# A change to a kernel

A Trainium2 kernel in Tile. Each change is traced through the code before it is run; then its result is given, and at the end why.

## The inputs

From the reference program:

~~~python
D_MODEL = 2048
BATCH = 1
SEQ = 256
DEPTH = 1
N_BRANCH = 4
BRANCH_WIDTH = 512
GLA_HEADS = 4
GLA_DK = 64
GLA_DV = 128
GLA_LOWRANK = 16
GLA_NORMALIZER = 16.0
GLA_CHUNK = 64
LRU_WIDTH = 512
LRU_BLOCKS = 4
LRU_BLOCK_DIM = LRU_WIDTH // LRU_BLOCKS
LRU_CONV = 4
LRU_C = 8.0
NSA_HEADS = 4
NSA_DH = 128
NSA_CMP_LEN = 32
NSA_CMP_STRIDE = 16
NSA_SEL_BLOCK = 64
NSA_SEL_TOPK = 16
NSA_WINDOW = 512
NSA_QBLOCK = 128
RWKV_HEADS = 8
RWKV_DH = 64
RWKV_WIDTH = RWKV_HEADS * RWKV_DH
RWKV_W_LORA = 96
RWKV_A_LORA = 96
RWKV_G_LORA = 256
RWKV_SPLITS = (RWKV_WIDTH, RWKV_WIDTH, RWKV_WIDTH, RWKV_W_LORA, RWKV_A_LORA, RWKV_G_LORA)
RWKV_IN = sum(RWKV_SPLITS)
NUM_BUCKETS = 32
MAX_DISTANCE = 128
D_FF = 5632
FFN_CONV = 3
IN_SPLITS = (
    GLA_HEADS * GLA_DK, GLA_HEADS * GLA_DK, GLA_HEADS * GLA_DV, GLA_HEADS * GLA_DV, GLA_LOWRANK,
    LRU_WIDTH, LRU_WIDTH,
    NSA_HEADS * NSA_DH, 6 * NSA_DH, 3 * NSA_HEADS,
    RWKV_IN,
    N_BRANCH * D_MODEL,
)
NEG_BIG = 1e9
~~~

The reference program's inputs, by name, type and shape:

~~~text
x: float32 [1, 256, 2048]
rel_bias: float32 [32, 4]
attn_norm: float32 [1, 2048]
ffn_norm: float32 [1, 2048]
w_in: float32 [1, 2048, 14044]
gla_w_gk: float32 [1, 16, 256]
gla_b_gk: float32 [1, 256]
gla_out_norm: float32 [1, 128]
lru_conv_w: float32 [1, 4, 512]
lru_conv_b: float32 [1, 512]
lru_w_a: float32 [1, 4, 128, 128]
lru_b_a: float32 [1, 512]
lru_w_i: float32 [1, 4, 128, 128]
lru_b_i: float32 [1, 512]
lru_lambda: float32 [1, 512]
nsa_cmp_pos: float32 [1, 32, 128]
nsa_cmp_k1: float32 [1, 4096, 128]
nsa_cmp_k2: float32 [1, 128, 128]
nsa_cmp_v1: float32 [1, 4096, 128]
nsa_cmp_v2: float32 [1, 128, 128]
nsa_q_norm: float32 [1, 128]
nsa_k_norm: float32 [1, 128]
rwkv_mu: float32 [1, 1984]
rwkv_w0: float32 [1, 512]
rwkv_w_lora: float32 [1, 96, 512]
rwkv_a0: float32 [1, 512]
rwkv_a_lora: float32 [1, 96, 512]
rwkv_g_lora: float32 [1, 256, 512]
rwkv_k_k: float32 [1, 512]
rwkv_k_a: float32 [1, 512]
rwkv_r_k: float32 [1, 8, 64]
rwkv_ln_w: float32 [1, 512]
rwkv_ln_b: float32 [1, 512]
w_branch: float32 [1, 4, 512, 2048]
w_out: float32 [1, 2048, 2048]
ffn_up: float32 [1, 2048, 11264]
ffn_conv_w: float32 [1, 3, 11264]
ffn_conv_b: float32 [1, 11264]
ffn_down: float32 [1, 5632, 2048]
~~~

## The kernel

This version passes the check below. Parts that the changes do not touch are left out, as marked.

~~~python
import math
from contextlib import contextmanager
import numpy as np
import concourse.bacc as bacc
import concourse.bass as bass
import concourse.tile as tile
from concourse import mybir
from concourse.bass_utils import run_bass_kernel_spmd
F32 = mybir.dt.float32
F32R = mybir.dt.float32r
U8 = mybir.dt.uint8
AF = mybir.ActivationFunctionType
ALU = mybir.AluOpType
MULT, ADD, SUB = ALU.mult, ALU.add, ALU.subtract
S = 256
D = 2048
P = 128
NB = 4
DFF = 5632
NEG = -1.0e30
C1 = -0.5 * math.exp(-0.5)
OFF = {}
_o = 0
for _n, _w in (
    ("gla_q", 256), ("gla_k", 256), ("gla_v", 512), ("gla_g", 512), ("gla_lr", 16),
    ("lru_x", 512), ("lru_g", 512), ("nsa_q", 512), ("kcmp", 128), ("vcmp", 128), ("kslc", 128),
    ("vslc", 128), ("kwin", 128), ("vwin", 128), ("gate", 12), ("rw_r", 512), ("rw_k", 512), ("rw_v", 512),
    ("rw_xw", 96), ("rw_xa", 96), ("rw_xg", 256), ("merge", 8192),
):
    OFF[_n] = (_o, _w)
    _o += _w
IN_TOTAL = _o
OFF["pad"] = (IN_TOTAL, 36)
FEAT_GROUPS = (
    ("r", ("rw_r",)),
    ("k", ("rw_k",)),
    ("misc", ("rw_xw", "gla_lr", "gate", "rw_xa", "pad", "rw_xg")),
    ("v", ("rw_v",)),
    ("lx", ("lru_x",)),
    ("lg", ("lru_g",)),
# ... lines 41 to 47 left out
WIDE = ("r", "gv", "nv")
FFN_PARTS = ((0, 8), (8, 15), (15, 22))
FEAT_W = {n: sum(OFF[m][1] for m in ms) for n, ms in FEAT_GROUPS}
PRM = {}
# ... lines 52 to 59 left out
NPRM = _o
CST = {}
# ... lines 62 to 68 left out
NCST = _o
def _t5_bucket(n):
    n = np.maximum(n, 0)
    nf = np.maximum(n, 1).astype(np.float32)
    large = 16 + (np.log(nf / np.float32(16)) / np.float32(math.log(128 / 16)) * np.float32(16)).astype(np.int32)
    large = np.minimum(large, 31)
    return np.where(n < 16, n, large)
def _constants():
    c = np.zeros((P, NCST), np.float32)
    def put(name, a, rows=slice(0, P)):
        o, w = CST[name]
        c[rows, o:o + w] = a
# ... lines 81 to 117 left out
def _chunks(w):
    k, n = w.shape
    b = 1024 // n
    return np.ascontiguousarray(w.reshape(k // (b * P), b, P, n).transpose(0, 2, 1, 3)).reshape(k // (b * P), P, b * n)
def _halves(w):
    return _chunks(np.concatenate([w[:, o:o + 256] for o in range(0, w.shape[1], 256)], 0))
# ... lines 124 to 140 left out
    def put(name, vec):
        o, w = PRM[name]
        prm[:, o:o + w] = np.reshape(vec, (w, P)).T
# ... lines 144 to 193 left out
class Kern:
    def __init__(self, tc, A, pools, probe=None):
        self.tc, self.nc, self.A = tc, tc.nc, A
        self.pools = pools
        self.probe = probe
        self.nt = 0
        self.flip = 0
    @contextmanager
    def at(self, band):
        tc = self.tc
        old = tc.cur_priority
        tc.cur_priority = self.bands.get(band, BAND[band])
        yield
        self.bands[band] = tc.cur_priority
        tc.cur_priority = old
    def sb(self, tag, shape, dt=F32, name=None):
        self.nt += 1
        return self.pools["m"].tile(list(shape), dt, tag=tag, bufs=BUFS[tag], name=f"{name or tag}_{self.nt}")
    def m4(self, name, a=4):
        t = self.sb("m4", [P, 1024], F32, name)
        return t.rearrange("p (a b) -> p a b", a=a)
    def ft(self, name, a=4):
        t = self.sb("ft", [P, 1024], F32, name)
        return t.rearrange("p (a b) -> p a b", a=a)
    def m2(self, name, a=2):
        t = self.sb("m2", [P, 512], F32, name)
        return t.rearrange("p (a b) -> p a b", a=a)
    def m1(self, name, a=4):
        t = self.sb("m1", [P, 256], F32, name)
        return t.rearrange("p (a b) -> p a b", a=a)
    def ps(self, name="mp"):
        self.nt += 1
        return self.pools["mp"].tile([P, 512], F32, tag="mp", name=f"{name}_{self.nt}")
    def sm(self, shape, name="sm"):
        self.nt += 1
        return self.pools["sm"].tile(list(shape), F32, tag=f"sm{self.nt}", bufs=1, name=f"{name}_{self.nt}")
    def col(self, name, j=0, n=1):
        o = PRM[name][0]
        return self.prm[:, o + j:o + j + n]
    def cst(self, name, rows=slice(0, P)):
        if name in self.plain:
            return self.plain[name]
        o, w = CST[name]
        return self.cstt[rows, o:o + w]
    def act(self, out, in_, func, scale=1.0, bias=0.0, **kw):
        return self.nc.scalar.activation(out, in_, func, bias=bias, scale=scale, **kw)
    def stt(self, out, in0, scalar, in1, op0, op1):
        return self.nc.vector.scalar_tensor_tensor(out, in0, scalar, in1, op0=op0, op1=op1)
    def tt(self, out, a, b, op, eng=None):
        return (eng or self.nc.vector).tensor_tensor(out, a, b, op=op)
    def ts(self, out, a, s1, s2, op0, op1=None, eng=None):
        if op1 is None:
            return (eng or self.nc.vector).tensor_scalar(out, a, s1, None, op0=op0)
        return (eng or self.nc.vector).tensor_scalar(out, a, s1, s2, op0=op0, op1=op1)
    def mm(self, out, lhsT, rhs, start=True, stop=True, **kw):
        return self.nc.tensor.matmul(out, lhsT, rhs, start=start, stop=stop, **kw)
    def stream(self, arr, c0, width, nblk):
        nc = self.nc
        nb, ns = 1024 // width, 512 // width
        for d in range(0, nblk, nb):
# ... lines 254 to 256 left out
            raw = self.pools["w"].tile([P, 1024], F32, tag="raw", bufs=BUFS["raw"], name=f"raw_{self.nt}")
# ... lines 258 to 269 left out
            for b in range(2):
                with self.at("split"):
                    self.nt += 1
                    wh = self.pools["w"].tile([P, 512], F32R, tag="wh", bufs=BUFS["wh"], name=f"wh_{self.nt}")
                    wl = self.pools["w"].tile([P, 512], F32R, tag="wl", bufs=BUFS["wl"], name=f"wl_{self.nt}")
                    rb = raw[:, b * 512:(b + 1) * 512]
                    nc.scalar.copy(wh, rb)
                    nc.vector.tensor_tensor(wl, rb, wh.bitcast(F32), op=SUB)
                for o in range(0, 512, width):
                    yield wh[:, o:o + width], wl[:, o:o + width]
    def acc(self):
        self.nt += 1
        t = self.pools["acc"].tile([P, 1024], F32, tag="acc", bufs=2, name=f"acc_{self.nt}")
        return t.rearrange("p (q h t) -> p q h t", q=2, h=2)
    def group_A(self, blocks, nblk, xk, cols=((0, 128), (128, 128)), tiles=None):
        ps = None
        if tiles is None:
            ps = self.acc()
            tiles = [ps[:, q] for q in range(2)]
        flat = [t.rearrange("p h t -> p (h t)") for t in tiles]
        with self.at("big"):
            for kk in range(nblk):
                wh, wl = next(blocks)
                x = xk(kk)
                for q, (o, w) in enumerate(cols):
                    m = self.mm(flat[q][0:w, :], wh[:, o:o + w], x.rearrange("p h t -> p (h t)"), start=(kk == 0), stop=False,
                                skip_group_check=True)
                    if self.pin:
                        self.tc.keep_in_program_order(m)
                        self.pin = False
                    self.mm(flat[q][0:w, 256:512], wl[:, o:o + w], x[:, 0, :], start=False, stop=(kk == nblk - 1),
                            skip_group_check=True)
        return ps
    def group_B(self, blocks, nblk, xk, width):
        v = self.acc().rearrange("p q h t -> p q (h t)")
        with self.at("big"):
            for kk in range(nblk):
                wh, wl = next(blocks)
                x = xk(kk)
                for tt in range(2):
                    ss = slice(tt * P, tt * P + P)
                    for pi, (a, b) in enumerate(((0, wh), (0, wl), (1, wh))):
                        self.mm(v[:, tt, 0:width], x[:, a, ss], b, start=(kk == 0 and pi == 0),
                                stop=(kk == nblk - 1 and pi == 2), skip_group_check=True)
        return v
    def fold(self, dst, ps, rows=P):
        self.nc.scalar.copy(dst, ps[0:rows, :, 0, :])
        self.tt(dst, dst, ps[0:rows, :, 1, :], ADD)
    def pair(self, tag, name):
        return self.sb(tag, [P, 2, 2, 256], F32R, name)
    def split(self, tag, src, name):
        hi, lo = (self.sb(tag, list(src.shape), F32R, name) for _ in range(2))
        self.nc.scalar.copy(hi, src)
        self.tt(lo, src, hi.bitcast(F32), SUB)
        return hi, lo
    def mm3(self, out, a, b, start=True, stop=True):
        for i, (x, y) in enumerate(((0, 0), (0, 1), (1, 0))):
            self.mm(out, a[x], b[y], start=(start and i == 0), stop=(stop and i == 2))
    def hilo(self, src, scale=1.0, names="x", tag="hh"):
        res = []
        for g in range(2):
            t, v = self.pair(tag, names), src[:, 2 * g:2 * g + 2, :]
            self.act(t[:, :, 0, :], v, AF.Copy, scale=scale)
            self.stt(t[:, :, 1, :], v, scale, t[:, :, 0, :].bitcast(F32), MULT, SUB)
            res.append(t)
        return res
    def norm_split(self, src, gname, k0, dst):
        for a in range(src.shape[1]):
            gn = self.col(gname, k0 + a)
            self.act(dst[:, a, 0, :], src[:, a, :], AF.Copy, scale=gn)
            self.stt(dst[:, a, 1, :], src[:, a, :], gn, dst[:, a, 0, :].bitcast(F32), MULT, SUB)
    def norm_sum(self, src, acc=None, sq=None):
        nc = self.nc
        sq = self.sb("th", [P, 4, 256], F32, "sq") if sq is None else sq
        self.act(sq, src, AF.Square)
        g = nc.gpsimd
        self.tt(sq[:, 0:2, :], sq[:, 0:2, :], sq[:, 2:4, :], ADD, g)
        red = self.m1("red", 1)[:, 0, :]
        self.tt(red, sq[:, 0, :], sq[:, 1, :], ADD, g)
        if acc is not None:
            self.tt(red, red, acc, ADD, g)
        return red
    def norm_fin(self, red, tok):
        nc = self.nc
        ps = self.ps("ss")
        with self.at("big"):
            self.mm(ps[:, 0:256], self.cst("ones"), red)
        rs = self.pools["c"].tile([P, 256], F32, tag="rs", bufs=1, name=f"rs_{self.nt}")
# ... lines 358 to 369 left out
    def scaled(self, t, ps, rows=P):
        self.fold(t, ps, rows)
        self.tt(t, t, self.rs4[0:rows, 0:t.shape[1], :], MULT)
    def feat(self, name, hk):
# ... lines 374 to 377 left out
        if name in ("lg", "gqk", "gg", "nkv", "nq"):
            F = self.ft(name)
        else:
            with self.at("evac"):
                F = self.sb("th", [P, 4, 256], F32, "F")
# ... lines 383 to 402 left out
    def setup(self):
        nc, A = self.nc, self.A
        self.bands = {}
        self.extras = []
        self.first = True
        self.loras = []
        self.pin = False
# ... lines 410 to 416 left out
        with self.at("load"):
            self.prm = c.tile([P, NPRM], F32, name="prm")
        xg, hl = [], []
        def piece(i):
            g, h = i // 2, i % 2
            if h == 0:
                xg.append(self.sb("mg", [P, 4, 256], F32, "xin"))
            hl.append(self.pair("hh", "h"))
            sl = slice(2 * h, 2 * h + 2)
            with self.at("load"):
                for n in ((0, 1), (1, 2)) if i == 0 else ((0, 2),):
                    nc.sync.dma_start(xg[g][:, 2 * h + n[0]:2 * h + n[1], :], A["xT"][:, 2 * i + n[0]:2 * i + n[1], :])
            with self.at("split"):
                self.norm_split(xg[g][:, sl, :], "attn_g", 2 * i, hl[i])
# ... lines 431 to 433 left out
        ones, eps = c.tile([P, P], F32, name="ones"), c.tile([P, 1], F32, name="eps")
        nc.gpsimd.memset(ones, 1.0)
        nc.gpsimd.memset(eps, 1e-6)
        self.plain = {"ones": ones, "eps6": eps}
        def consts():
            self.cstt = c.tile([P, NCST], F32, name="cstt")
            self.load_after(self.hl[7][0:1, 1, 1, 0:1], self.cstt, A["cst"])
        self.consts = consts
        return xg
    def shift_evac(self, dst, ps, mu0, n, rows=P):
        for j in range(n):
            m, om = self.col("mu", mu0 + j), self.omu[:, mu0 + j:mu0 + j + 1]
            self.act(dst[0:rows, j, :], ps[0:rows, j, :], AF.Identity, scale=om[0:rows])
            self.stt(dst[0:rows, j, 1:], ps[0:rows, j, :255], m[0:rows], dst[0:rows, j, 1:], MULT, ADD)
    def rwkv_in(self, name, ps):
# ... lines 449 to 457 left out
        elif name == "v":
            self.rw_v = self.ft("rw_v")
            self.shift_evac(self.rw_v, ps, 8, 4)
        else:
            self.pk = self.sb("pk", [P, 256], F32, "pk")
# ... lines 463 to 470 left out
    def load_after(self, dep, dst, src):
        d = dst[0:1]
        while len(d.shape) > 2:
            d = d[:, 0]
        with self.at("load"):
            self.nc.gpsimd.tensor_copy(d[:, 0:1], dep)
            self.nc.sync.dma_start(dst, src)
    def lora_load(self, name, dep):
        t = self.sb("mg", [P, 2, 512], F32, name)
        self.load_after(dep[0:1, 0, 0:1], t, self.A[name].rearrange("p (a n) -> p a n", a=2))
        self.loras.append(t)
    def masks_load(self, dep):
        c, nc = self.pools["c"], self.nc
        self.gm = c.tile([P, 7, P], U8, name="gm")
        self.hst = c.tile([P, 4, P], F32R, name="hst")
        gmf = self.m4("gmf", 8)[:, 0:7, :]
        hs = self.m2("hstf", 4)
        self.load_after(dep[0:1, 0, 0:1], gmf, self.A["gmask"].rearrange("p (l t) -> p l t", l=7))
        self.load_after(dep[0:1, 0, 0:1], hs, self.A["hst"].rearrange("p (j t) -> p j t", j=4))
        with self.at("mix"):
            nc.gpsimd.tensor_copy(self.gm, gmf)
            nc.vector.tensor_copy(self.hst, hs)
    def rwkv_lora(self):
        nc = self.nc
        lora, gl = self.loras
        hw0 = self.sm([P, 4], "hw0")
        self.ts(hw0, self.col("w0", 0, 4), 0.5, None, MULT)
        ha0 = self.sm([P, 4], "ha0")
        self.ts(ha0, self.col("a0", 0, 4), 0.5, None, MULT)
        tw = self.m1("tw", 1)
        self.act(tw[0:96, 0, :], self.pk[0:96, :], AF.Tanh)
        thw, tha = self.m4("thw"), self.m4("tha")
        f2 = lambda t: t.rearrange("p a t -> p (a t)")
        lora = [t.rearrange("p (a n) -> p a n", a=2) for t in self.split("mg", f2(lora), "lora")]
        for src, idx, bias, dst in ((tw, 0, hw0, thw), (self.rw_xa, 1, ha0, tha)):
            src = self.split("m1", src[0:96, 0, :], "ls")
            for jp in range(2):
                ps = self.ps("lora")
                for q in range(2):
                    j = 2 * jp + q
                    self.mm3(ps[:, q * 256:q * 256 + 256], [t[0:96, idx, j * 128:(j + 1) * 128] for t in lora], src)
                    self.act(dst[:, j, :], ps[:, q * 256:q * 256 + 256], AF.Tanh, scale=0.5, bias=bias[:, j:j + 1])
        self.rw_tha = tha
        lw = self.m4("lw")
        self.ts(lw, thw, C1, C1, MULT, ADD)
        b = self.m4("bcum")
        for j in range(4):
            nc.vector.tensor_tensor_scan(b[:, j, :], self.cst("rst"), lw[:, j, :], 0.0, op0=MULT, op1=ADD)
        self.ein, self.eneg = self.m4("ein"), self.m4("eneg")
        self.act(self.ein, b, AF.Exp)
        self.act(self.eneg, b, AF.Exp, scale=-1.0)
        sg = self.m2("sg")
        self.act(sg, self.rw_xg, AF.Tanh, scale=0.5)
        self.ts(sg, sg, 0.5, 0.5, MULT, ADD)
        gl = [t.rearrange("p (a n) -> p a n", a=2) for t in self.split("mg", f2(gl), "gl")]
        sg = [t.rearrange("p (a n) -> p a n", a=2) for t in self.split("m2", f2(sg), "sg")]
        self.rw_g = self.m4("rw_g")
        for jp in range(2):
            ps = self.ps("gl")
            for q in range(2):
                j = 2 * jp + q
                for kk in range(2):
                    self.mm3(ps[:, q * 256:q * 256 + 256], [t[:, kk, j * 128:(j + 1) * 128] for t in gl], [t[:, kk, :] for t in sg],
                             start=(kk == 0), stop=(kk == 1))
            nc.scalar.copy(self.rw_g[:, 2 * jp:2 * jp + 2, :], ps.rearrange("p (q t) -> p q t", q=2))
    def head_norm(self, sq4, sel, pre, post):
        nc = self.nc
        ps = self.ps("hn")
        for j in range(4):
            self.mm(ps[32 * j:32 * j + 32, 0:256], sel, sq4[:, j, :], tile_position=(0, 32 * j))
        st = self.m1("st", 1)[:, 0, :]
        pre(st, ps[:, 0:256])
        for t in range(2):
            nc.vector.reciprocal(st[:, t * P:(t + 1) * P], st[:, t * P:(t + 1) * P])
        ih = self.sb("m1", [P, 256], F32R, "ih")
        il = self.sb("m1", [P, 256], F32R, "il")
        nc.scalar.copy(ih, st)
        self.tt(il, st, ih.bitcast(F32), SUB)
        for jp in range(2):
            pb = self.ps("hb")
            for q in range(2):
                for n, v in enumerate((ih, il)):
                    self.mm(pb[:, q * 256:(q + 1) * 256], self.hst[:, 2 * jp + q, :], v, start=(n == 0), stop=(n == 1))
            post(jp, pb.rearrange("p (q t) -> p q t", q=2))
    def rwkv_kk(self):
        nc = self.nc
        hs = self.cst("hs")
        self.hs = hs
        kk = self.m4("kk")
        for j in range(4):
            nc.gpsimd.tensor_scalar(kk[:, j, :], self.rw_k[:, j, :], self.col("k_k", j), None, op0=MULT)
        sq = self.m4("kksq")
        self.act(sq, kk, AF.Square)
        def pre(out, ps):
            self.ts(out, ps, 1e-24, None, ALU.max)
            self.act(out, out, AF.Sqrt)
        def post(jp, pb):
            self.tt(kk[:, 2 * jp:2 * jp + 2, :], kk[:, 2 * jp:2 * jp + 2, :], pb, MULT)
        self.head_norm(sq, hs, pre, post)
        self.rw_kk = kk
        hka = self.sm([P, 4], "hka")
        self.ts(hka, self.col("k_a", 0, 4), 0.5, None, MULT)
        oka = self.sm([P, 4], "oka")
        self.ts(oka, hka, -1.0, 1.0, MULT, ADD)
        k2 = self.m4("k2")
        for j in range(4):
            self.act(k2[:, j, :], self.rw_tha[:, j, :], AF.Identity, scale=hka[:, j:j + 1], bias=oka[:, j:j + 1])
        self.tt(k2, k2, self.rw_k, MULT, nc.gpsimd)
        self.rw_k2 = k2
        bb = self.m4("bb")
        self.ts(bb, self.rw_tha, 0.5, 0.5, MULT, ADD)
        self.tt(bb, bb, kk, MULT)
        self.rw_b = bb
        rk = self.m4("rk")
        self.tt(rk, self.rw_r, k2, MULT, nc.gpsimd)
        self.rw_rk = rk
    def rwkv_ops(self, c):
        nc = self.nc
        cs = slice(c * 64, c * 64 + 64)
        v = lambda t: t[:, :, cs]
        T = {}
        ops = self.sb("ops", [P, 1280], F32, "ops")
        bk = ops[:, 0:768].rearrange("p (j a s) -> p j a s", j=4, a=3)
        ar = ops[:, 768:1280].rearrange("p (j a s) -> p j a s", j=4, a=2)
        self.tt(bk[:, :, 0, :], v(self.rw_b), v(self.eneg), MULT)
        self.tt(bk[:, :, 1, :], v(self.rw_k2), v(self.eneg), MULT)
        nc.scalar.copy(bk[64:128, :, 2, :], bk[64:128, :, 0, :])
        self.stt(ar[:, :, 0, 1:], self.rw_kk[:, :, c * 64 + 1:c * 64 + 64], -1.0, self.ein[:, :, c * 64:c * 64 + 63], MULT, MULT)
        self.act(ar[:, :, 0, 0:1], self.rw_kk[:, :, c * 64:c * 64 + 1], AF.Copy, scale=-1.0)
        self.tt(ar[:, :, 1, :], v(self.rw_r), v(self.ein), MULT)
        T["ar"], T["bk"] = ar, bk
        return T
    def flat(self, t):
        return t.rearrange("p j s -> p (j s)")
    def rwkv_blocks(self, Ts):
        nc = self.nc
        H = (slice(0, 64), slice(64, 128))
        n = self.m4("N", 16)
        nd = self.pools["d"].tile([16, P, 64], F32, name="n_rows")
        zd = self.pools["d"].tile([2, 2, 16, 2, 32, 16], F32, name="z_rows")
        for c in range(4):
            ar, bk = Ts[c]["ar"], Ts[c]["bk"]
            pv = self.ps("N")[:, 0:256].rearrange("p (j s) -> p j s", j=4)
            for j in range(4):
                for h in H:
                    self.mm(pv[h, j, :], ar[h, j, 0, :], bk[h, j, 0, :])
            sl = slice(4 * c, 4 * c + 4)
            self.tt(n[:, sl, :], pv, self.cst("mN").unsqueeze(1).broadcast_to([P, 4, 64]), MULT)
            nc.sync.dma_start(nd[sl].rearrange("u p s -> p u s"), n[:, sl, :])
        nb = self.sb("mg", [P, 32, 32], F32, "N32")
        zb = self.m2("Z32", 32)
        tmp = self.m1("ztmp", 1)[:, 0, :]
        nc.sync.dma_start(self.flat(zb), self.A["z0"])
        for hf in range(2):
            for q in range(2):
                o = 64 * hf + 32 * q
                nc.sync.dma_start(nb[o:o + 32], nd.rearrange("u (a t) s -> (u a) t s", a=2)[:, 32 * q:32 * q + 32, 32 * q:32 * q + 32])
        for k in range(31):
            r, w = 31 - k, min(k + 1, 16)
            t = tmp[:, 0:r * w].rearrange("p (r w) -> p r w", r=r)
            self.tt(t, nb[:, k + 1:, k:k + 1].broadcast_to([P, r, w]), zb[:, k:k + 1, 0:w].broadcast_to([P, r, w]), MULT, nc.gpsimd)
            self.tt(zb[:, k + 1:, 0:w], zb[:, k + 1:, 0:w], t, ADD, nc.gpsimd)
        y = self.m4("Zb", 16)
        nc.gpsimd.memset(y, 0.0)
        nc.sync.dma_start(zd.rearrange("f q u a t s -> (f q u a) t s"), zb)
        for a in range(2):
            for q in range(2):
                for hf in range(2):
                    o, c0 = 64 * a + 32 * q, 32 * q + 16 * hf
                    nc.sync.dma_start(y[o:o + 32, :, c0:c0 + 16], zd[hf, q, :, a].rearrange("u t s -> t u s"))
        self.rw_n, self.rw_zb = n, y
    def rwkv_corners(self):
        nc = self.nc
        n, y = self.rw_n, self.rw_zb
        z = self.m4("Z", 16)
        self.tc.keep_in_program_order(nc.vector.transpose(self.flat(z), self.flat(y)))
        ps1 = self.ps("P").rearrange("p (u s) -> p u s", u=16)
        pp = self.m2("pp", 16)
        lo, hi = slice(0, 32), slice(32, 64)
        for u in range(16):
            for o in (0, 64):
                self.mm(ps1[o:o + 32, u, :], n[o + 32:o + 64, u, lo], z[o + 32:o + 64, u, hi], tile_position=(o + 32, o))
        ps2 = self.ps("ZP").rearrange("p (u s) -> p u s", u=16)
        for o, eng in ((0, nc.scalar.copy), (64, nc.vector.tensor_copy)):
            r = slice(o, o + 32)
            eng(pp[r], ps1[r])
            for u in range(16):
                self.mm(ps2[r, u, :], y[r, u, lo], pp[r, u, :], tile_position=(o, o))
            eng(z[r, :, hi], ps2[r])
        self.rw_z = z
    def rwkv_pre(self, c, T):
        nc = self.nc
        ar, bk = T["ar"], T["bk"]
        cs = slice(c * 64, c * 64 + 64)
        H = (slice(0, 64), slice(64, 128))
        mt = self.sb("m4", [P, 2, 4, 128], F32, "mt")
        mask = self.cst("mM").unsqueeze(1).broadcast_to([P, 4, 128])
        for par in range(2):
            h = H[par]
            ps = self.ps("M")
            for j in range(4):
                self.mm(ps[:, j * 128:(j + 1) * 128], bk[h, j, par:par + 2, :].rearrange("p a b -> p (a b)"),
                        ar[h, j, :, :].rearrange("p a b -> p (a b)"))
            self.tt(mt[:, par], ps.rearrange("p (j t) -> p j t", j=4), mask, MULT)
        T["mt"] = mt
        T["z"], T["mt"] = self.rw_z[:, 4 * c:4 * c + 4, :], mt
        uv = self.sb("m2", [P, 4, 2, 64], F32, "uv")
        nc.gpsimd.memset(uv[0:64, :, 0, :], 0.0)
        nc.gpsimd.memset(uv[64:128, :, 1, :], 0.0)
        ps = self.ps("VT").rearrange("p (j a i) -> p j a i", j=4, a=2)
        idn = self.cst("ident")
        for j in range(4):
            self.mm(ps[64:128, j, 0, :], self.rw_v[0:64, j, cs], idn[0:64, 0:64])
            self.mm(ps[0:64, j, 1, :], self.rw_v[64:128, j, cs], idn[64:128, 64:128])
        nc.scalar.copy(uv[64:128, :, 0, :], ps[64:128, :, 0, :])
        nc.scalar.copy(uv[0:64, :, 1, :], ps[0:64, :, 1, :])
        T["uv"] = uv
        if c < 3:
            ec = self.rw_ec[:, :, c:c + 1]
            ht = self.sb("m4", [P, 4, 3, 64], F32, "ht")
            self.tt(ht[:, :, 0:2, :].rearrange("p j a s -> p j (a s)"), bk[:, :, 0:2, :].rearrange("p j a s -> p j (a s)"),
                    ec.broadcast_to([P, 4, 128]), MULT)
            nc.scalar.copy(ht[64:128, :, 2, :], ht[64:128, :, 0, :])
            tk = self.sb("m2", [P, 2, 4, 64], F32, "tk")
            for par in range(2):
                h = H[par]
                ps = self.ps("TK")[:, 0:256].rearrange("p (j d) -> p j d", j=4)
                for j in range(4):
                    nc.tensor.transpose(ps[:, j, :], ht[h, j, par:par + 2, :].rearrange("p a b -> p (a b)"), idn[h, h])
                nc.scalar.copy(tk[:, par], ps)
            T["tk"] = tk
        return T
    def rwkv_chain(self, c, T, st):
        nc = self.nc
        H = (slice(0, 64), slice(64, 128))
        ar, mt, z, uv = T["ar"], T["mt"], T["z"], T["uv"]
        g4 = lambda n: self.ps(n)[:, 0:256].rearrange("p (j s) -> p j s", j=4)
        ps = g4("G")
        for j in range(4):
            for par in range(2):
                h = H[par]
                self.mm(ps[h, j, :], mt[:, par, j, 0:64], uv[:, j, par, :], start=True, stop=(st is None))
                if st is not None:
                    self.mm(ps[h, j, :], ar[h, j, 0, :], st[h, j, :], start=False, stop=True)
        g = self.m1("G")
        nc.scalar.copy(g, ps)
        ps = g4("U")
        for j in range(4):
            for h in H:
                self.mm(ps[h, j, :], z[h, j, :], g[h, j, :])
        nc.vector.tensor_copy(uv[0:64, :, 0, :], ps[0:64])
        nc.scalar.copy(uv[64:128, :, 1, :], ps[64:128])
        new = None
        if c < 3:
            tk = T["tk"]
            ps = g4("S")
            for j in range(4):
                for par in range(2):
                    self.mm(ps[H[par], j, :], tk[:, par, j, :], uv[:, j, par, :])
            new = self.sb("st", [P, 4, 64], F32, "st")
            if st is None:
                nc.vector.tensor_copy(new, ps)
            else:
                sd = self.m1("sd")
                ec = self.rw_ec[:, :, c:c + 1]
                self.tt(sd, st, ec.broadcast_to([P, 4, 64]), MULT, nc.gpsimd)
                self.tt(new, sd, ps, ADD)
        ps = g4("Yo")
        for j in range(4):
            for par in range(2):
                h = H[par]
                self.mm(ps[h, j, :], uv[:, j, par, :], mt[:, par, j, 64:128], start=True, stop=(st is None))
                if st is not None:
                    self.mm(ps[h, j, :], st[h, j, :], ar[h, j, 1, :], start=False, stop=True)
        nc.scalar.copy(self.rw_y[:, :, c * 64:c * 64 + 64], ps)
        return new
    def rwkv_post(self):
        nc = self.nc
        y = self.rw_y
        bd = self.cst("bd1")
        yc = self.m4("yc")
        for jp in range(2):
            ps = self.ps("mean")
            sl = slice(2 * jp, 2 * jp + 2)
            self.mm(ps, bd, y[:, sl, :].rearrange("p a t -> p (a t)"))
            self.stt(yc[:, sl, :], ps.rearrange("p (q t) -> p q t", q=2), -1.0 / 64, y[:, sl, :], MULT, ADD)
        sq = self.m4("ysq")
        self.act(sq, yc, AF.Square)
        def pre(out, ps):
            self.act(out, ps, AF.Sqrt, scale=1.0 / 64, bias=self.cst("epsln"))
        def post(jp, pb):
            for q in range(2):
                j = 2 * jp + q
                self.stt(yc[:, j, :], yc[:, j, :], self.col("ln_w", j), pb[:, q, :], MULT, MULT)
        self.head_norm(sq, self.hs, pre, post)
        bon = self.m4("bon")
        for jp in range(2):
            ps = self.ps("bon")
            for q in range(2):
                j = 2 * jp + q
                bdr = self.sb("bdr", [P, P], F32, "bdr")
                nc.gpsimd.tensor_scalar(bdr, bd, self.col("r_k", j), None, op0=MULT)
                self.mm(ps[:, q * 256:(q + 1) * 256], bdr, self.rw_rk[:, j, :])
            sl = slice(2 * jp, 2 * jp + 2)
            self.tt(bon[:, sl, :], ps.rearrange("p (q t) -> p q t", q=2), self.rw_v[:, sl, :], MULT)
        for j in range(4):
            self.stt(yc[:, j, :], yc[:, j, :], self.col("ln_b", j), bon[:, j, :], ADD, ADD)
        self.tt(yc, yc, self.rw_g, MULT)
        return yc
    def rwkv_head(self):
        self.rwkv_kk()
        self.rw_ec = self.sm([P, 4, 4], "ec")
        self.nc.vector.tensor_copy(self.rw_ec, self.ein[:, :, 63:256:64])
        self.rw_T = [self.rwkv_ops(c) for c in range(4)]
        self.rwkv_blocks(self.rw_T)
    def rwkv(self):
        Ts = self.rw_T
        self.rw_y = self.m4("rw_y")
        self.rwkv_pre(0, Ts[0])
        st = None
        for c in range(4):
            if c < 3:
                self.rwkv_pre(c + 1, Ts[c + 1])
            st = self.rwkv_chain(c, Ts[c], st)
        return self.rwkv_post()
    def gelu2(self, out, x, tmp):
        self.act(tmp, x, AF.Square)
        self.ts(tmp, tmp, 0.044715, 1.0, MULT, ADD)
        self.tt(tmp, tmp, x, MULT)
        self.act(tmp, tmp, AF.Tanh, scale=math.sqrt(2.0 / math.pi))
        self.stt(out, tmp, 1.0, x, ADD, MULT)
    def lru_in(self, name, ps):
        if name == "lx":
            xc = self.ft("xc")
            for j in range(4):
                self.act(xc[:, j, :], ps[:, j, :], AF.Identity, scale=self.col("conv_w", 12 + j), bias=self.col("conv_b", j))
                for k in (2, 1, 0):
                    d = 3 - k
                    self.stt(xc[:, j, d:], ps[:, j, :S - d], self.col("conv_w", 4 * k + j), xc[:, j, d:], MULT, ADD)
            self.lr_xc = xc
        else:
            self.lr_g = ps
    def lru(self):
        nc = self.nc
        yh = lambda n: self.sb("yh", [P, 4, 256], F32, n)
        self.gelu2(self.lr_g, self.lr_g, yh("gtmp"))
        lam = self.col("lam", 0, 4)
        na, e, den = self.sm([P, 4]), self.sm([P, 4]), self.sm([P, 4])
        self.act(na, lam, AF.Abs)
        self.act(e, na, AF.Exp, scale=-1.0)
        self.ts(den, e, 2.0, None, ADD)
        nc.vector.reciprocal(den, den)
        s, s2, acc = self.sm([P, 4]), self.sm([P, 4]), self.sm([P, 4])
        self.tt(s, e, den, MULT)
        self.tt(s2, s, s, MULT)
        self.ts(acc, s2, 1.0 / 17, None, MULT)
        for n in range(7, 0, -1):
            self.stt(acc, acc, 1.0 / (2 * n + 1), s2, ADD, MULT)
        self.stt(acc, acc, 1.0, s, ADD, MULT)
        mn, hl, nhl = self.sm([P, 4]), self.sm([P, 4]), self.sm([P, 4])
        self.ts(mn, lam, 0.0, None, ALU.min)
        self.stt(hl, acc, -2.0, mn, MULT, ADD)
        self.ts(hl, hl, 4.0, None, MULT)
        self.ts(nhl, hl, -1.0, None, MULT)
        hba, hbi = self.sm([P, 4]), self.sm([P, 4])
        self.ts(hba, self.col("b_a", 0, 4), 0.5, None, MULT)
        self.ts(hbi, self.col("b_i", 0, 4), 0.5, None, MULT)
        wt = self.sb("yh", [P, 8, 128], F32, "lru_w")
        nc.gpsimd.dma_start(wt, self.A["lru_w"].rearrange("p (a n) -> p a n", a=8))
        xc = self.lr_xc
        a, th2, ti = self.m4("la"), self.m4("th2"), yh("ti")
        for gate in range(2):
            for jp in range(2):
                ps = self.ps("lg")
                for q in range(2):
                    j = 2 * jp + q
                    pq = ps[:, q * 256:(q + 1) * 256]
# ... lines 848 to 868 left out
    def gla_in(self, name, ps):
        nc = self.nc
        if name == "gqk":
            self.ts(ps[:, 0:2, :], ps[:, 0:2, :], 0.125, None, MULT)
            self.gl_qk = ps
        elif name == "gv":
            v = self.ft("glv", 2)
            for tt in range(2):
                self.act(v[:, tt, :], ps[:, tt, :], AF.Copy, scale=self.rtok[:, tt:tt + 1])
            self.gl_v = v
        else:
            self.gl_g = ps
    def gla_decay(self):
        nc = self.nc
        sw = self.m1("wgk", 1)
        nc.gpsimd.dma_start(sw[:, 0, :], self.A["sw2"][:, 256:512])
        ps = self.ps("gz")
        for j in range(2):
# ... lines 887 to 899 left out
    def gla(self):
        nc = self.nc
        H = (slice(0, 64), slice(64, 128))
# ... lines 903 to 905 left out
        self.stt(self.gl_g, t, 1.0, self.gl_g, ADD, MULT)
        st = [self.m2("gst", 4) for _ in range(2)]
        idb = self.cst("ident").unsqueeze(1).broadcast_to([P, 4, 128])
        def scores(Q, K):
            out = []
            for par in range(2):
                h = H[par]
                ps = self.ps("gs").rearrange("p (a t) -> p a t", a=4)
                for j in range(2):
                    for tl in range(2):
                        sl = slice(tl * 128, tl * 128 + 128)
                        self.mm(ps[:, 2 * j + tl, :], K[h, j, sl], Q[h, j, sl])
                out.append(ps)
            return out
        ps = scores(qk[:, 0:2, :], qk[:, 2:4, :])
        for par in range(2):
            self.tt(st[par], ps[par], idb, MULT)
        sx = self.m2("gsx", 4)
        for lv in range(8):
# ... lines 925 to 932 left out
            self.tt(qe[:, 0:2, :], qk[:, 0:2, :], e, MULT)
            self.tt(qe[:, 2:4, :], qk[:, 2:4, :], e, MULT, nc.gpsimd)
            if lv == 6:
                for par in range(2):
                    h = H[par]
                    ps = self.ps("gy")[0:64, 0:256].rearrange("p (a t) -> p a t", a=4)
                    for j in range(2):
                        for tl in range(2):
                            s0 = tl * 128
                            self.mm(ps[:, 2 * j + tl, :], qe[h, 2 + j, s0:s0 + 64], qe[h, j, s0 + 64:s0 + 128])
                    nc.vector.tensor_copy(st[par][0:64, :, 64:128], ps)
            elif lv < 6:
                ps = scores(qe[:, 0:2, :], qe[:, 2:4, :])
                mask = self.gm[:, lv:lv + 1, :].broadcast_to([P, 4, 128])
                for par in range(2):
                    nc.vector.copy_predicated(st[par], mask, ps[par])
            else:
                for par in range(2):
                    h = H[par]
                    ps = self.ps("gx")[:, 0:256].rearrange("p (j t) -> p j t", j=2)
                    for j in range(2):
                        self.mm(ps[:, j, :], qe[h, 2 + j, 0:128], qe[h, j, 128:256])
                    nc.scalar.copy(sx[:, 2 * par:2 * par + 2, :], ps)
        o = self.m4("go")
        v = self.gl_v
        for j in range(2):
            ps = self.ps("go")
            for par in range(2):
                hh = 2 * j + par
                vs = slice(hh * 128, hh * 128 + 128)
                pq = ps[:, par * 256:(par + 1) * 256]
                self.mm(pq[:, 0:128], v[:, 0, vs], st[par][:, 2 * j, :])
                self.mm(pq[:, 128:256], v[:, 0, vs], sx[:, 2 * par + j, :], start=True, stop=False)
                self.mm(pq[:, 128:256], v[:, 1, vs], st[par][:, 2 * j + 1, :], start=False, stop=True)
            nc.scalar.copy(o[:, 2 * j:2 * j + 2, :], ps.rearrange("p (q t) -> p q t", q=2))
        sq = self.m4("gosq")
        self.act(sq, o, AF.Square)
        hg = self.sm([P, 1], "hg")
        self.ts(hg, self.col("gla_g"), 0.5, None, MULT)
        def pre(out, ps):
            self.act(out, ps, AF.Sqrt, scale=1.0 / 128, bias=self.cst("eps6"))
        def post(jp, pb):
            sl = slice(2 * jp, 2 * jp + 2)
            self.tt(o[:, sl, :], o[:, sl, :], pb, MULT)
# ... lines 977 to 980 left out
    def nsa_bias(self):
        nc = self.nc
        oh = self.sb("m4", [P, 1024], F32, "oh")
        nc.gpsimd.dma_start(oh[0:33, 0:388], self.A["oh"])
        ps = self.ps("rb")
        self.mm(ps[0:4, 0:384], oh[0:33, 384:388], oh[0:33, 0:384])
        row = self.m2("row", 1)
        nc.vector.tensor_copy(row[0:4, 0, 0:384], ps[0:4, 0:384])
        dr = self.pools["d"].tile([4, 128, 384], F32, name="bias_rows")
        nc.gpsimd.dma_start(dr, row[0:4, :, 0:384].broadcast_to([4, 128, 384]))
        tz = self.m4("tz")
        src = bass.AP(tensor=dr.tensor, offset=dr.offset + 127, ap=[[383, 128], [128 * 384, 4], [1, 256]])
        nc.gpsimd.dma_start(tz, src)
        self.ns_tz = tz
        bc = self.sm([P, 2, 4, 15], "bc")
        nc.gpsimd.memset(bc, NEG)
        nc.vector.tensor_copy(bc[:, 0, :, 0:7], tz[:, :, 159:256:16])
        nc.vector.tensor_copy(bc[:, 1, :, :], tz[:, :, 31:256:16])
        self.ns_bc = bc
    def nsa_gates(self):
        g = self.sm([P, 2, 12], "gate")
        ps = self.ps("gt")
        for tt in range(2):
            self.nc.tensor.transpose(ps[:, tt * 124:tt * 124 + 124], self.pk[0:124, tt * 128:(tt + 1) * 128], self.cst("ident")[0:124, 0:124])
        for tt in range(2):
            self.act(g[:, tt, :], ps[:, tt * 124 + 112:tt * 124 + 124], AF.Tanh, scale=0.5)
        self.ts(g, g, 0.5, 0.5, MULT, ADD)
        self.ns_g = g
    def nsa_in(self, name, ps):
        nc = self.nc
        if name == "nkv":
            self.ns_kv = ps
        elif name == "nv":
            v = self.sb("xg", [P, 512], F32, "nv").rearrange("p (a t) -> p a t", a=2)
            for tt in range(2):
                self.act(v[:, tt, :], ps[:, tt, 0:256], AF.Copy, scale=self.rtok[:, tt:tt + 1])
            self.ns_v = v
        else:
            self.ns_q = ps
# ... lines 1020 to 1025 left out
        for tt in range(2):
# ... lines 1027 to 1035 left out
    def nsa_blocks(self):
        nc = self.nc
        kv = self.ns_kv
        ps = self.ps("c1")
        self.ns_c1 = ps
        def part(w, qr, X):
            with self.at("load"):
                self.nt += 1
                rv = self.pools["w"].tile([P, 8, 128], F32, tag="raw", bufs=BUFS["raw"], name=f"raw_{self.nt}")
                nc.sync.dma_start(rv, self.A["cmp1"][4 * w + qr].rearrange("p (l j) -> p l j", l=8))
            with self.at("mix"):
                for l in range(8):
                    a = l % 4
                    self.mm(ps[32 * a:32 * a + 15, 128 * w:128 * w + 128], X[:, 8 * qr + l, :], rv[:, l, :],
                            start=(qr == 0 and l < 4), stop=(qr == 3 and l >= 4), tile_position=(0, 32 * a))
            self.pin = True
        for w in range(2):
            X = self.m2("cx", 1)[:, 0, 0:480].rearrange("p (l n) -> p l n", l=32)
# ... lines 1054 to 1063 left out
    def nsa_compress(self):
# ... lines 1065 to 1067 left out
        for w in range(2):
            hid, tmp = self.sm([P, 15], "hid"), self.sm([P, 15], "hidt")
            part = self.sb("bdr", [P, P], F32, "c1p")
            nc.gpsimd.memset(part, 0.0)
            for a in range(4):
                r = slice(32 * a, 32 * a + 15)
                (nc.scalar.copy if a % 2 else nc.vector.tensor_copy)(part[r], self.ns_c1[r, 128 * w:128 * w + 128])
            ph = self.ps("c1s")
            self.mm(ph[:, 0:15], part, self.cst("sel4"))
            nc.scalar.copy(hid, ph[:, 0:15])
            self.gelu2(hid, hid, tmp)
            self.ts(hid, hid, 0.5, None, MULT)
            res.append(hid)
        sw = self.m1("cw2", 2)
        nc.gpsimd.dma_start(sw, self.A["sw2"][:, 0:256].rearrange("p (a n) -> p a n", a=2))
        ps = self.ps("c2")
        self.mm(ps[:, 0:15], sw[:, 0, :], res[0])
# ... lines 1085 to 1087 left out
        vc = self.sm([P, 128], "vc")
        nc.scalar.copy(vc[0:15, :], ps[0:15, 128:256])
        self.ns_vc = vc
        sq = self.m2("ksq")
# ... lines 1092 to 1111 left out
    def nsa(self):
        nc = self.nc
        q, rq, kn, kc, vc, v, tz = self.ns_q, self.ns_rq, self.ns_kn, self.ns_kc, self.ns_vc, self.ns_v, self.ns_tz
        AX = mybir.AxisListType.X
        y = self.m4("nsy")
        idn = self.cst("ident")
        vs, ks = self.split("ops", v, "v"), self.split("ops", kn, "kn")
        ps = self.ps("nc").rearrange("p (a n) -> p a n", n=64)
        lc = self.sm([P, 8, 15], "lc")
        for tt in range(2):
# ... lines 1122 to 1135 left out
        for tt in range(2):
            L = 128 * (tt + 1)
# ... lines 1138 to 1156 left out
            for h in range(4):
                for a in range(2):
                    nc.gpsimd.tensor_scalar(pts[h][:, a, :], pts[h][:, a, :], ws[:, h, 1 + a:2 + a], None, op0=MULT)
            srcs = [(None, 0)] + [(a, s) for a in range(2) for s in range(tt + 1)]
            po = self.ps("no")
            for n, (a, st) in enumerate(srcs):
                pp = self.ps("ptp").rearrange("p (h t) -> p h t", h=4)
                rows = 15 if a is None else 128
                for h in range(4):
                    src = lt[:, h, :] if a is None else pts[h][:, a, st * 128:(st + 1) * 128]
                    nc.tensor.transpose(pp[0:rows, h, :], src, idn)
                if a is None:
                    pT = self.m2("pT", 4)
                    nc.scalar.copy(pT[0:rows], pp[0:rows])
                    self.mm(po, vc[0:15, :], pT[0:rows].rearrange("p h t -> p (h t)"), start=(n == 0), stop=False)
                else:
                    cs = slice(a * 128, (a + 1) * 128)
                    self.mm3(po, [t[:, st, cs] for t in vs], self.split("m2", pp.rearrange("p h t -> p (h t)"), "pT"),
                             start=False, stop=(n == len(srcs) - 1))
            nc.vector.tensor_copy(y[:, :, tt * 128:(tt + 1) * 128], po.rearrange("p (h t) -> p h t", h=4))
        return y
    def gates(self, th, h, blocks, hk):
        ps = self.group_A(blocks, 16, hk)
        with self.at("evac"):
            t = th[:, 2 * h:2 * h + 2, :]
            self.scaled(t, ps)
            self.act(t, t, AF.Tanh, scale=0.5)
    def branch(self, n, cg, h, yk, th, first):
        ps = self.group_A(self.stream(self.A["w_branch"], (4 * n + cg) * 2 + h, 256, 4), 4, yk)
        with self.at("evac"):
# ... lines 1187 to 1192 left out
            else:
                b = self.sb("fd", [P, 2, 256], F32, "b")
                self.fold(b, ps)
                self.stt(t, t, 1.0, b, ADD, MULT)
                self.tt(m, m, t, ADD, self.nc.gpsimd)
    def tick(self, most=0):
        if len(self.pending) > most:
            self.pending.pop(0)()
    def pairs(self, hl):
        return lambda kk: hl[kk // 2][:, kk % 2]
    def full(self, out):
# ... lines 1204 to 1206 left out
        def feats(names, fn):
            for n in names:
                ps = self.feat(n, hk)
                if n == "r":
                    def norm(ps=ps, fn=fn):
                        with self.at("evac"):
                            red = None
                            for g in range(4):
                                red = self.norm_sum(xg[g], red, xg[g])
                            self.norm_fin(red, True)
                            fn("r", ps)
                        self.lora_load("lora", self.rw_r)
# ... lines 1219 to 1247 left out
        feats(("v",), self.rwkv_in)
        merge(1, y, True, self.rwkv_corners)
        with self.at("mix"):
            y = self.hilo(self.rwkv(), names="yd", tag="yh")
# ... lines 1252 to 1277 left out
        with self.at("evac"):
            self.prm2 = self.sb("xg", [P, 88, 4], F32, "prm2")
            nc.gpsimd.dma_start(self.prm2, self.A["prm2"].rearrange("p (a b) -> p a b", b=4))
            red = None
        blocks = self.stream(self.A["w_out"], 0, 256, 128)
        for og in range(4):
            with self.at("evac"):
                xr = self.sb("mg", [P, 4, 256], F32, "xres")
                nc.gpsimd.dma_start(xr, self.A["xT"][:, 4 * og:4 * og + 4, :])
                x2.append(xr)
            for h in range(2):
# ... lines 1289 to 1340 left out
BAND = {"load": 0, "split": 1_000_000, "evac": 2_000_000, "mix": 3_000_000, "big": 4_000_000}
BUFS = {"raw": 5, "wh": 6, "wl": 6, "hh": 8, "m4": 8, "fd": 1, "ft": 3, "mg": 4, "yh": 2, "ops": 4, "m2": 4, "m1": 4, "st": 2, "bdr": 3,
        "pk": 1, "xa": 1, "xg": 1, "th": 2}
def open_pools(tc, stack):
    e = stack.enter_context
    return {
        "c": e(tc.tile_pool(name="c", bufs=1)),
        "sm": e(tc.tile_pool(name="sm", bufs=1)),
        "w": e(tc.tile_pool(name="w", bufs=1)),
        "m": e(tc.tile_pool(name="m", bufs=1)),
        "mp": e(tc.tile_pool(name="mp", bufs=4, space=bass.MemoryType.PSUM)),
        "acc": e(tc.tile_pool(name="acc", bufs=2, space=bass.MemoryType.PSUM)),
        "d": e(tc.tile_pool(name="d", bufs=1, space=bass.MemoryType.DRAM)),
    }
def kernel(**inputs):
    from contextlib import ExitStack
    arrays = _layout({k: np.asarray(v) for k, v in inputs.items()})
    nc = bacc.Bacc("TRN2", target_bir_lowering=False, num_devices=1)
    A = {n: nc.dram_tensor("in_" + n, a.shape, mybir.dt.from_np(a.dtype), kind="ExternalInput").ap() for n, a in arrays.items()}
    out = nc.dram_tensor("out", (P, 16, S), F32, kind="ExternalOutput").ap()
    with tile.TileContext(nc, schedule_with_timeline_sim=True) as tc, ExitStack() as stack:
        Kern(tc, A, open_pools(tc, stack)).full(out)
    r = run_bass_kernel_spmd(nc, [{"in_" + n: a for n, a in arrays.items()}], core_ids=[0])
    o = np.asarray(r.results[0]["out"])
    return np.ascontiguousarray(o.transpose(2, 1, 0).reshape(1, S, D))
~~~

## The check

Each version is built for the chip and then run in the instruction-level simulator with its race detector on. The run must end, and the outputs must be finite and agree with the reference within bounds. A version can fail by a data race, a semaphore race, a deadlock, NaN or inf, wrong values, a read of memory that it has not written, or a refusal by the build. The simulator fills memory that was never written with NaN and refuses most reads of bytes that still belong to an earlier tile. Tile gives a tile its slot at its first write; tiles of one tag take their slots in the order in which the code first writes them, while other ready work may be reordered; a deadlock over slots is found when the kernel is built.

## Change 1, to the kernel above

~~~diff
--- before.py
+++ after.py
@@ -675,8 +675,6 @@
         T["mt"] = mt
         T["z"], T["mt"] = self.rw_z[:, 4 * c:4 * c + 4, :], mt
         uv = self.sb("m2", [P, 4, 2, 64], F32, "uv")
-        nc.gpsimd.memset(uv[0:64, :, 0, :], 0.0)
-        nc.gpsimd.memset(uv[64:128, :, 1, :], 0.0)
         ps = self.ps("VT").rearrange("p (j a i) -> p j a i", j=4, a=2)
         idn = self.cst("ident")
         for j in range(4):
@@ -708,8 +706,8 @@
         ps = g4("G")
         for j in range(4):
             for par in range(2):
-                h = H[par]
-                self.mm(ps[h, j, :], mt[:, par, j, 0:64], uv[:, j, par, :], start=True, stop=(st is None))
+                h, o = H[par], H[1 - par]
+                self.mm(ps[h, j, :], mt[o, par, j, 0:64], uv[o, j, par, :], start=True, stop=(st is None))
                 if st is not None:
                     self.mm(ps[h, j, :], ar[h, j, 0, :], st[h, j, :], start=False, stop=True)
         g = self.m1("G")
~~~

### Trace

1. The diff by hunk.
- Hunk 1, `rwkv_pre`: removes two GpSimd memsets on `uv` (tag `m2`, 4 slots, shape [128, 4, 2, 64]), regions `[0:64, :, 0, :]` and `[64:128, :, 1, :]`.
- Hunk 2, `rwkv_chain`: the first G matmul now reads `mt[o, par, j, 0:64]` and `uv[o, j, par, :]` with `o = H[1 - par]`, so K falls from 128 to 64. The output `ps[h, j, :]`, one `mp` PSUM tile of one bank, is unchanged.

2. Does G still read the bytes that the memsets wrote? `uv` is filled by `nc.scalar.copy(uv[64:128, :, 0, :], ...)` and `nc.scalar.copy(uv[0:64, :, 1, :], ...)`.
- par=0: o = 64:128, and the read is `uv[64:128, j, 0, :]`, written by the first copy.
- par=1: o = 0:64, and the read is `uv[0:64, j, 1, :]`, written by the second copy.
- `mt[:, par]` is written on all 128 partitions by the masked `tt`.
Both new reads fall on written bytes.

3. Do other readers need the zeros? The S matmul reads `uv[:, j, par, :]` and the Yo matmul reads the same, all 128 partitions. Both follow `nc.vector.tensor_copy(uv[0:64, :, 0, :], ps[0:64])` and `nc.scalar.copy(uv[64:128, :, 1, :], ps[64:128])`. These cover exactly the two regions for all j, at every c from 0 to 3. No unwritten read is left.

4. Is the sum the same? The dropped rows are partitions h, where `uv` held zero, so their products added nothing. The arithmetic is unchanged.

5. Which waits leave with the memsets? G no longer waits on GpSimd. The first write of `uv` becomes the scalar copy after VT, later than before and still ahead of the first write of `tk` in code order. A slot held for a shorter time in the same tag order adds no cycle over the four `m2` slots.

6. Are the new operands legal? lhsT [64, 64] and rhs [64, 64] both start at partition 64 (par=0) or 0 (par=1). The output starts at 0 or 64. The tiles are (row 64, col 0) and (row 0, col 64). The Trainium skill, "TensorE: Matmul & The Clock Gate", allows starts at 0/32/64/96, with the row taken from the operands and the column from the output. The VT matmuls already use these two positions. The build has no ground for refusal here.

7. G at c=0, `st is None`. Each matmul has start and stop set.
- j=0, par=0: row 64, output partitions 0:64, columns 0:64.
- j=0, par=1: row 0, output partitions 64:128.
- j=3 repeats this on columns 192:256.
Row tile 64 writes only quadrants 0-1, and row tile 0 only quadrants 2-3. The two row tiles never share a bank × quadrant in this trip.

8. G at c=1, and likewise c=2 and c=3, where `st` exists. For j=0, par=0:
- A: `mt[64:128, 0, 0, 0:64]`, row tile 64, start=True, into `ps[0:64, 0, :]`.
- B: `self.mm(ps[h, j, :], ar[h, j, 0, :], st[h, j, :], start=False, stop=True)`, row tile 0, into the same `ps[0:64, 0, :]`.
For par=1, A is row tile 0 and B is row tile 64, both into `ps[64:128, 0, :]`. Each of the 8 pairs per chunk writes the same 64 columns of one bank × quadrant from different row tiles.

9. What orders A before B? Before the change A spanned all 128 rows and shared rows 0:63 with B. Now the row groups are disjoint. The TensorE page states that matmuls start and end in program order, but that different row groups run concurrently, about 4 ns apart. The Trainium skill, "PSUM — Partial Sum Buffer", states that different row tiles cannot access one bank at the same time, that software must synchronise them, and that such writes raised error 1004 at four or more fp32 columns. Here there are 64. Tile gives two TensorE instructions queue order only, which does not cover row tiles. B's waits on `st` and `ar` come from VectorE and ScalarE and say nothing of A's completion. No printed line separates the pair.

10. Remaining places. Written-bits: each start=True clears quadrants of h only, after the earlier group there has issued its last matmul, so the accumulation flags stay sound. The Yo pair keeps a full 128-row first matmul and is untouched. No space grows.

11. Weighing. Unwritten reads, values, slots and legality close in steps 2 to 6, and c=0 closes in step 7. The one fault is the unordered pair of row-tile writes into one PSUM bank × quadrant. It is present on every schedule from the G group of c=1 onward. The forecast is a PSUM bank conflict reported as a data race.

Verdict before the run: it fails with a data race (chance of passing: 17 in 100).

### Result

The version failed with a data race.

~~~text
PsumBankConflict: PSUM bank conflict (core 0): PE WRITE(G_449_3259) and the earlier PE WRITE(G_449_3259) both use PSUM bank 0, partitions 0-31, and nothing orders them: the earlier instruction is PE instruction #1298 and engine PE is only synchronized with PE instructions through #1284. PSUM collision: two Tensor Engine matmuls from different row tiles (stationary operands at SBUF partitions 64 and 0, tiling mode 64x64) write the same PSUM bank quadrant (partitions 0-63 and 0-63) without ordering. The PE array runs different row tiles of one tiling mode concurrently; on trn2 this is NRT error 1004 (PSUM_COLLISION) at 4 or more fp32 columns per matmul and silently wrong sums at 1-2 columns.
Prior Instruction I-3260 :  PE Matmult out=[dt.float32@G_449_3259_set:[[512, 64], [1, 64]]] in=[dt.float32@uv_428_3147_set+32768:[[512, 64], [1, 64]], dt.float32@mt_425_3134_set+65536:[[1024, 64], [1, 64]]] start_tensor_calc=True stop_tensor_calc=False tile_size=(64, 64) tile_position=(64, 0) 
Current Instruction I-3261 :  PE Matmult out=[dt.float32@G_449_3259_set:[[512, 64], [1, 64]]] in=[dt.float32@st_438_3206_set:[[256, 64], [1, 64]], dt.float32@ops_158_1045_set+768:[[1280, 64], [1, 64]]] start_tensor_calc=False stop_tensor_calc=True tile_size=(64, 64) tile_position=(0, 0) 
~~~

## Trying a fix

Steps 8 and 9 found it: I-3260, `mt` by `uv` at row tile 64, and I-3261, `ar` by `st` at row tile 0, both write `G_449`, partitions 0-63. A repair must give each product its own bank in `rwkv_chain`, then add them.

~~~diff
--- before.py
+++ after.py
@@ -705,12 +705,15 @@
         g4 = lambda n: self.ps(n)[:, 0:256].rearrange("p (j s) -> p j s", j=4)
         ps = g4("G")
+        pc = None if st is None else g4("Gs")
         for j in range(4):
             for par in range(2):
                 h, o = H[par], H[1 - par]
-                self.mm(ps[h, j, :], mt[o, par, j, 0:64], uv[o, j, par, :], start=True, stop=(st is None))
+                self.mm(ps[h, j, :], mt[o, par, j, 0:64], uv[o, j, par, :])
                 if st is not None:
-                    self.mm(ps[h, j, :], ar[h, j, 0, :], st[h, j, :], start=False, stop=True)
+                    self.mm(pc[h, j, :], ar[h, j, 0, :], st[h, j, :])
         g = self.m1("G")
         nc.scalar.copy(g, ps)
+        if pc is not None:
+            self.tt(g, g, pc, ADD)
         ps = g4("U")
         for j in range(4):
~~~

Within each PSUM tile, every quadrant now receives writes from one row tile only, and the sum is made in `g` with one PSUM input. G and Gs hold two of the four `mp` slots until `g` is read out; both wait only on earlier work, so no slot cycle is expected. The total of PSUM banks stays eight. The extra fp32 rounding should be small. The remaining risk is another tile holding `mp` slots or a row-tile conflict hidden so far. Chance of passing: 90 in 100.

The patched version passed the check.

The run confirms that the patch cures the fault and that the sums stay within bounds; the patched version was not run on a chip. The memsets stay out and G keeps K=64. The price is one more `mp` slot and one VectorE add per chunk with `st`. The try puts the end of the two slots too late: G's is free once the scalar copy has read it and Gs's once the add has, and neither waits until `g` is read. "A repair must give each product its own bank" is too strong: operands laid out so that both products use one row tile could share the bank.

## Why change 1 failed

The rule that decides the case comes from the message and from the Trainium skill, "PSUM — Partial Sum Buffer", which agree: matmuls from different row tiles of one tiling mode must not write one bank × quadrant unsynchronised. Before the change the first matmul read `mt[:, par, j, 0:64]` over 128 rows, so it and its partner were not two row tiles of one mode. At 64 fp32 columns the skill gives error 1004 on a chip (not run).

The trace in hindsight. Steps 8 and 9 decided it. Two statements were too narrow. Step 8, "one bank × quadrant": each pair covers 64 partitions, two quadrants. Step 9, "shared rows 0:63 with B": that holds for par=0, and for par=1 the shared rows were 64 to 127. Step 10 rests the written-bits on issue order, which step 9 had just found not to order row tiles: the second matmul at one j and the first, with start set, at the next j also wrote the same quadrants from different row tiles. The patched version parts these too, since G and Gs each take one row tile per quadrant. The first result settles steps 5 and 6 as far as the build goes, since that version built without deadlock or refusal. The pass of the patched version bears out steps 2 and 3, and step 4 within bounds, with the two products now added in `g` instead of in PSUM.

To carry over. When a change narrows a matmul's contraction below 128 partitions, work out its row tile from the operands' start partition. Compare it with every other matmul of the same tile size that writes the same PSUM bank and quadrants, its accumulation partner first.
